# A change to a kernel

A Trainium2 kernel in raw Bass. Each change is traced through the code before it is run; then its result is given, and at the end why.

## The inputs

From the reference program:

~~~python
D_MODEL = 1024
BATCH = 1
SEQ = 1024
DEPTH = 2
SSM_HEADS = 16
SSM_HEAD_DIM = 64
SSM_INNER = SSM_HEADS * SSM_HEAD_DIM
SSM_GROUPS = 2
SSM_STATE = 128
SSM_CONV = 5
SSM_CHUNK = 128
SSM_XBC = SSM_INNER + 2 * SSM_GROUPS * SSM_STATE
POOL_WIDTH = D_MODEL
POOL_WINDOWS = (2, 4, 8, 16)
POOL_GROUP = POOL_WIDTH // len(POOL_WINDOWS)
EVEN_IN = SSM_INNER + SSM_XBC + 2 * SSM_HEADS + POOL_WIDTH
EVEN_MIX = SSM_INNER + POOL_WIDTH
ATT_HEADS = 8
ATT_HEAD_DIM = 64
ATT_BLOCK = 128
REL_BUCKETS = 32
REL_MAX_DIST = 128
FF = 2816
FF_CONV = 3
EPS = 1e-6
N_EVEN = (DEPTH + 1) // 2
N_ODD = DEPTH // 2
kernel_name = 'hybrid_ssd_pool_diffattn_encoder'
~~~

The reference program's inputs, by name, type and shape:

~~~text
x: float32 [1, 1024, 1024]
c: float32 [1, 1024]
norm_g: float32 [2, 4, 1024]
w_ada: float32 [2, 1024, 6144]
b_ada: float32 [2, 6144]
e_w_in: float32 [1, 1024, 3616]
e_conv_w: float32 [1, 5, 1536]
e_conv_b: float32 [1, 1536]
e_dt_bias: float32 [1, 2, 16]
e_a_log: float32 [1, 2, 16]
e_d_skip: float32 [1, 16]
e_ssm_norm: float32 [1, 1024]
e_pool_w: float32 [1, 4, 256, 256]
e_pool_scale: float32 [1, 1024]
e_w_out: float32 [1, 2048, 1024]
o_w_qkv: float32 [1, 1024, 3072]
o_lam_q1: float32 [1, 64]
o_lam_k1: float32 [1, 64]
o_lam_q2: float32 [1, 64]
o_lam_k2: float32 [1, 64]
o_subln: float32 [1, 128]
o_w_o: float32 [1, 1024, 1024]
rel_table: float32 [32, 8]
f_w_up: float32 [2, 1024, 5632]
f_conv_w: float32 [2, 3, 2816]
f_conv_b: float32 [2, 2816]
f_w_down: float32 [2, 2816, 1024]
~~~

## The kernel

This version passes the check below. Parts that the changes do not touch are left out, as marked.

~~~python
from contextlib import ExitStack
import numpy as np
import concourse.bass as bass
from concourse import mybir
P = 128
SEQ = 1024
D = 1024
KT = D // P
CH = SEQ // P
HALF = 512
SSM_HEADS, SSM_HEAD_DIM, SSM_GROUPS, SSM_STATE = 16, 64, 2, 128
HPG = SSM_HEADS // SSM_GROUPS
SSM_XBC = 1024 + 2 * SSM_GROUPS * SSM_STATE
POOL_WINDOWS = (2, 4, 8, 16)
ATT_HEADS, ATT_DH = 8, 64
FF = 2816
EPS = 1e-6
LAM_INIT = 0.8 - 0.6 * float(np.exp(-0.3))
MASKED = -float(2 ** 100)
STRIP = 2048 - P
# ... lines 21 to 24 left out
ds = bass.ds
P_BADA, P_C, P_SSMN, P_PSC, P_SUBLN = 0, 96, 104, 112, 120
P_NG, P_CW = 0, 64
P_FCW, P_FCB, P_CB = 0, 66, 110
U_DT, U_U, U_XS, U_Z = 0, 1, 9, 21
# ... lines 30 to 38 stand in the diff
        base = (nc.sbuf_base + 31) // 32 * 32
        KB = 1024
        def at(name, kb, shape, dt=F32):
            return nc.alloc_sbuf_tensor_at(name, shape, dt, offset=base + int(kb * KB))
        def sem(name):
            return ctx.enter_context(nc.semaphore(name))
# ... lines 45 to 57 left out
        frow = at("bias_rows", AR + 34, [ATT_HEADS, 2048])
        relt = at("rel_table", AR + 42, [32, ATT_HEADS])
        xbc = at("xbc_T", AR, [P, 12, SEQ])
        ada_w = at("ada_w", AR + 48, [P, 2, 8, 256])
        ada_w0 = at("ada_w_first", 32, [P, ADA_START // 2, 8, 512])
        CPW = 1028
        cp = at("conv_in", AR + 64, [P, 2, CPW])
        ca = at("conv_acc", AR + 72.25, [P, 2, SEQ])
# ... lines 66 to 73 left out
        MS = AR + 82
        ident = at("ident", MS, [P, P])
        ones = at("ones", MS + 0.5, [P, P])
        par = at("params", MS + 1, [P, 4, P])
# ... lines 78 to 82 left out
        eps = at("eps", MS + 3.8125, [P, 8])
        lamv = at("lam_v", MS + 3.875, [P, 8])
        credit = at("credit", MS + 4, [P, 8])
        ada_r = [at("ada_part0", AR + 80.25, [P, 256]), at("ada_part1", MS + 4.25, [P, 256])]
        nlam = at("neg_lam", MS + 3.9375, [P, 8])
        pG = ctx.enter_context(nc.psum_tensor("psum_gemm", [P, 2, 1024], F32))
        pM = ctx.enter_context(nc.psum_tensor("psum_misc", [P, 2, 1024], F32))
# ... lines 90 to 94 left out
        o_dram = scratch("o_scratch", [ATT_HEADS, P, SEQ])
        dt_dram = scratch("dt_scratch", [32, SEQ])
        f_dram = scratch("bias_scratch", [ATT_HEADS, 2048])
        skew_dram = scratch("skew_scratch", [ATT_HEADS, P, STRIP])
        s_phase = sem("phase_done")
        s_loaded = [sem("w_loaded0"), sem("w_loaded1")]
        s_hi, s_lo, s_used = sem("w_hi_done"), sem("w_lo_done"), sem("w_used")
        s_par, s_xin = sem("params_loaded"), [sem("x_loaded0"), sem("x_loaded1")]
# ... lines 103 to 109 stand in the diff
        s_adaF = [sem(f"ada_first_loaded{n}") for n in range(4)]
        s_adaL, s_mods = [sem("ada_loaded0"), sem("ada_loaded1")], sem("mods_done")
        s_adaP, s_adaV, s_apc, s_avc = (sem("ada_batch_pool"), sem("ada_batch_dve"), sem("ada_step_pool"),
                                        sem("ada_step_dve"))
        s_red = sem("ada_part_summed")
# ... lines 115 to 121 left out
        s_evin = [sem("inproj_evacuated0"), sem("inproj_evacuated1")]
        s_win, s_edge, s_pg = sem("window_sums"), sem("edges_done"), sem("pool_g_done")
        s_ypm, s_ype = sem("yp_product"), sem("yp_evacuated")
        s_yps = [sem("yp_saved0"), sem("yp_saved1")]
        s_dts = sem("dt_saved")
        s_cch, s_conv, s_silu = sem("conv_step"), sem("conv_done"), sem("silu_done")
        s_zs = [sem("z_saved0"), sem("z_saved1")]
        s_init = sem("pads_zeroed")
        def unit_src(w, kt0, nk, c0, cw):
            return w.rearrange("(k p) n -> p k n", p=P)[:, ds(kt0, nk), ds(c0, cw)]
        def load_unit(sp, u0, i, src):
            s, nk = u0 % 2, src.shape[1]
            if u0 >= 2:
                sp.wait_ge(s_lo, u0 - 1 + 2 * i)
            sp.dma_start(w_raw[:, s, :].rearrange("p (k c) -> p k c", k=nk), src).then_inc(s_loaded[s], 16)
        def split_hi(act, u0, i=0):
            s = u0 % 2
            act.wait_ge(s_loaded[s], 16 * (u0 // 2 + 1) + 16 * i)
            if u0 >= 2:
                act.wait_ge(s_used, u0 - 1 + 2 * i)
            act.activation(w_hi[:, s], w_raw[:, s], ACT.Copy).then_inc(s_hi, 1)
        def split_lo(dve, u0, i=0):
            s = u0 % 2
            dve.wait_ge(s_hi, u0 + 1 + 2 * i)
            dve.tensor_tensor(w_lo[:, s], w_raw[:, s], w_hi[:, s].bitcast(F32), ALU.subtract).then_inc(s_lo, 1)
# ... lines 147 to 167 left out
        add_p = [sum({"x": 0, "O": 0, "X": 1}[c] for c in KIND[:e]) for e in range(10)]
        add_v = [sum({"x": KT - 1, "O": KT - 1, "X": 4}[c] for c in KIND[:e]) for e in range(10)]
        splits = [sum(KIND[f] in "xX" or f == 1 for f in range(e)) for e in range(10)]
# ... lines 171 to 177 left out
        def o_square_dve(dve, e, k):
# ... lines 179 to 181 left out
            dve.tensor_tensor(sq_sum[:], sq_sum[:], sq[:, k % 2], ALU.add).then_inc(s_addV, 1)
# ... lines 183 to 186 left out
        def add_squares(eng, e, dst, src, added):
            eng.wait_ge(s_sq, KT * e + max(dst, src) + 1)
            eng.tensor_tensor(O[:, dst], O[:, dst], O[:, src], ALU.add).then_inc(added, 1)
        def sums_pe(pe, tile, first=True, last=True):
            for c in range(CH):
                mm = pe.matmul(pM[:, 1, c:c + 1], tile[:, c * P:(c + 1) * P], ones[:, 0:1],
# ... lines 193 to 197 left out
        def rows_pe(pe, e):
            pe.wait_ge(s_rs, e + 1)
            for c in range(CH):
                last = pe.matmul(pM[:, rows_slot(e), c * P:(c + 1) * P], rs[:, c:c + 1].to_broadcast([P, P]), ident[:],
                                 start=True, stop=True)
            last.then_inc(s_R, 1)
        def std_act(act, e):
            act.wait_ge(s_squ, e + 1)
            act.activation(std[:, 0:8], pM[:, 1, 0:8], ACT.Sqrt, bias=eps[:, 0:1], scale=1.0 / D).then_inc(s_std, 1)
# ... lines 207 to 209 left out
        def scale_dve(dve, e, src, a):
            dve.wait_ge(s_R, e + 1)
            for k in range(KT):
                dve.scalar_tensor_tensor(O[:, k], src[:, k], a(k), pM[:, rows_slot(e)], ALU.mult, ALU.mult).then_inc(s_t1, 1)
                yield k
        RES_POOL = (0, 3, 6)
        def res_p(e, k):
            return len(RES_POOL) * (e // 2 - 1) + RES_POOL.index(k) + 1
        def res_v(e, k):
            return (KT - len(RES_POOL)) * (e // 2 - 1) + k - sum(p < k for p in RES_POOL) + 1
        def residual(who, eng, e, g):
# ... lines 221 to 231 left out
            elif who == "act":
# ... lines 233 to 236 left out
            elif who == "dve":
                rstd_dve(eng, e)
                for k in scale_dve(eng, e, O, g):
                    if k not in RES_POOL:
                        eng.wait_ge(s_t1, KT * e + k + 1)
                        eng.tensor_tensor(X[:, k], X[:, k], O[:, k], ALU.add).then_inc(s_resV, 1)
# ... lines 243 to 249 left out
            else:
                for k in RES_POOL:
                    eng.wait_ge(s_t1, KT * e + k + 1)
                    eng.tensor_tensor(X[:, k], X[:, k], O[:, k], ALU.add).then_inc(s_resP, 1)
                    if k == 0 and not last:
                        add_squares(eng, e + 1, 0, 1, s_addP)
        def norm(who, eng, e, src, a, b, between=None):
            between = between or (lambda eng: None)
            n = splits[e]
            def lo(k, done):
# ... lines 260 to 262 left out
                if b and who == "dve":
                    i = eng.scalar_tensor_tensor(Hl[:, k], O[:, k], b(k), Hh[:, k].bitcast(F32), ALU.add, ALU.subtract)
# ... lines 265 to 270 left out
            elif who == "act":
                std_act(eng, e)
                between(eng)
                for k in range(KT):
                    eng.wait_ge(s_t1, KT * e + k + 1)
                    if b:
                        eng.activation(Hh[:, k], O[:, k], ACT.Identity, bias=b(k)).then_inc(s_nh, 1)
                        if 1 <= k <= LO_POOL:
                            eng.wait_ge(s_nh, KT * n + k)
                            eng.activation(O[:, k - 1], O[:, k - 1], ACT.Identity, bias=b(k - 1)).then_inc(s_nt, 1)
                    else:
                        eng.activation(Hh[:, k], O[:, k], ACT.Copy).then_inc(s_nh, 1)
            elif who == "dve":
# ... lines 284 to 303 left out
                    also(k)
            return wait
        def a_of(n):
            return lambda k: coef[:, n, k:k + 1]
# ... lines 308 to 328 stand in the diff
            n = 7 * (ada_owner(b)[1] - 1)
            for k in range(KT):
                c = cs_c[:, k:k + 1]
                if k:
                    dve.wait_ge(s_avc, n + k)
                if k == KT - 1 and b >= 2:
                    dve.wait_ge(s_red, b - 1)
                if k == 0:
                    dve.tensor_scalar(w[:, 0], w[:, 0], c, None, ALU.mult).then_inc(s_avc, 1)
                elif k < KT - 1:
# ... lines 339 to 347 stand in the diff
            pool.tensor_tensor(w[:, 0:4], w[:, 0:4], w[:, 4:8], ALU.add).then_inc(s_apc, 1)
            pool.wait_ge(s_apc, n + 2)
            pool.tensor_tensor(w[:, 0:2], w[:, 0:2], w[:, 2:4], ALU.add).then_inc(s_apc, 1)
            pool.wait_ge(s_apc, n + 3)
# ... lines 352 to 370 stand in the diff
        w_out = io["e_w_out"][0]
        def pool_tile(j):
            return 2 * (3 - j // 2) + j % 2
        def in_cols(u):
            if u < U_U:
                return 1024 + SSM_XBC + 32 - P
            if u < U_XS:
                return 1024 + SSM_XBC + 32 + pool_tile(u - U_U) * P
            if u < U_Z:
                return 1024 + (u - U_XS) * P
            return (u - U_Z) * P
        def ada_of(u):
# ... lines 383 to 392 stand in the diff
            n_par = 0
            def prow(tile, r0, ap):
                nonlocal n_par
                sp.dma_start(rows[r0:r0 + ap.shape[0], tile, :], ap).then_inc(s_par, 16)
# ... lines 397 to 403 left out
            prow(1, P_CW, io["e_conv_w"][0].rearrange("j (r c) -> (j r) c", c=P))
            prow(2, P_FCW, io["f_conv_w"][0].rearrange("j (r c) -> (j r) c", c=P))
            prow(2, P_FCB, io["f_conv_b"].rearrange("l (r c) -> (l r) c", c=P))
            prow(2, P_CB, io["e_conv_b"].rearrange("a (r c) -> (a r) c", c=P))
# ... lines 408 to 417 left out
            for n in range(ADA_START // 2):
                if n == 3:
                    for u in range(2):
                        load_unit(sp, u, 0, unit_src(w_in, 0, 8, in_cols(u), P))
                sp.dma_start(ada_w0[:, n], unit_src(io["w_ada"][0], 0, 8, n * 512, 512)).then_inc(s_adaF[n], 16)
            sp.wait_ge(s_xC, KT)
            sp.wait_ge(s_fs, 16)
            sp.dma_start(pool_w[:], io["e_pool_w"][0].rearrange("g (k p) d -> p (g k) d", p=P)).then_inc(s_pconst, 16)
            sp.dma_start(edge[:], io["pool_edge"].rearrange("(o g) e -> o g e", o=1).to_broadcast([P, 4, 16])
                         ).then_inc(s_pconst, 16)
            load_unit(sp, 2, 0, unit_src(w_in, 0, 8, in_cols(2), P))
            sp.wait_ge(s_nlV, KT - LO_POOL)
            sp.wait_ge(s_nlP, LO_POOL)
            for u in range(0, U_OUTB):
                if 3 <= u + 3 < U_OUTB:
                    load_unit(sp, u + 3, 0, unit_src(w_in, 0, 8, in_cols(u + 3), P))
                for b in ada_of(u + 1) if u + 1 < U_OUTB else ():
                    ada_load(sp, b)
            stream_rest(sp)
        def stream_rest(sp):
            def pairs(u0, n, src):
                with sp.Fori(0, n // 2) as i:
                    for s in range(2):
                        load_unit(sp, u0 + s, i, src(2 * i + s))
            pairs(U_OUTB, 8, lambda j: unit_src(w_out, 8, 8, j * P, P))
            pairs(U_OUTA, 8, lambda j: unit_src(w_out, 0, 8, j * P, P))
            ffn_stream(sp, 0, U_FFN0)
            wq = io["o_w_qkv"][0]
            for v in range(3 * ATT_HEADS):
                if v == 2:
                    sp.wait_ge(s_resV, res_v(4, KT - 1))
                    sp.wait_ge(s_resP, res_p(4, RES_POOL[-1]))
                    sp.dma_start(x_dram.rearrange("k p s -> p k s"), X[:]).then_inc(s_xsp, 16)
                h, j = v // 3, v % 3
                load_unit(sp, U_ATT + v, 0, unit_src(wq, 0, 8, (h + 8 * (1, 0, 2)[j]) * P, P))
            for j in range(8):
# ... lines 454 to 457 left out
                load_unit(sp, U_WO + j, 0, unit_src(io["o_w_o"][0], 0, 8, j * P, P))
            ffn_stream(sp, 1, U_FFN1)
        def ffn_stream(sp, layer, u0):
            wu, wd = io["f_w_up"][layer], io["f_w_down"][layer]
            with sp.Fori(0, 5) as i:
                for j in range(12):
                    u = u0 + j
                    s = u % 2
                    sp.wait_ge(s_lo, u - 1 + 12 * i)
                    if j < 8:
                        src = unit_src(wu, 0, 8, (j % 2) * FF + (j // 2) * P + i * 512, P)
                    else:
                        src = unit_src(wd, i * 4, 4, (j - 8) * 256, 256)
                    sp.dma_start(w_raw[:, s, :].rearrange("p (k c) -> p k c", k=src.shape[1]), src
                                 ).then_inc(s_loaded[s], 16)
            for j in range(4):
                load_unit(sp, u0 + 60 + j, 0, unit_src(wu, 0, 8, (j % 2) * FF + (20 + j // 2) * P, P))
            for j in range(2):
# ... lines 476 to 483 stand in the diff
            pool.affine_select(out=ident[:], in_=ident[:], compare_op=ALU.not_equal, fill=1.0, base=0,
                               pattern=[[-1, P]], channel_multiplier=1).then_inc(s_ident, 1)
            pool.wait_ge(s_fc, 4)
            pool.dma_start(f_dram, frow[:]).then_inc(s_fs, 16)
            pool.wait_ge(s_cs, 1)
            for b in ADA_POOL:
                ada_pool(pool, b)
# ... lines 491 to 498 stand in the diff
            last.then_inc(s_parT, 1)
            pe.wait_ge(s_lam, 1)
            pe.matmul(pG[:, 0, 0:2], ones[0:64, :], lamv[0:64, 4:6], start=True, stop=True).then_inc(s_f, 1)
# ... lines 502 to 521 left out
        def setup_act(act):
            act.wait_ge(s_parC, 4)
            act.activation(cs_c[:], par[:, 0, P_C:P_C + 8], ACT.Silu).then_inc(s_cs, 1)
# ... lines 525 to 527 left out
        def setup_dve(dve):
            dve.wait_ge(s_parT, 1)
            for t in range(4):
                dve.tensor_copy(par[:, t, 0:PR[t]], pM[:, 0, t * P:t * P + PR[t]]).then_inc(s_parC, 1)
# ... lines 532 to 535 left out
            dve.scalar_tensor_tensor(nlam[:, 0:1], nlam[:, 2:3], -LAM_INIT, nlam[:, 1:2], ALU.add, ALU.subtract
                                     ).then_inc(s_lam, 1)
            dve.wait_ge(s_parC, 4)
            dve.tensor_scalar(nlam[:, 4:5], par[:, 0, P_SUBLN:P_SUBLN + 1], 1.0 - LAM_INIT, None, ALU.mult
# ... lines 540 to 551 left out
            ada_dve(dve, ADA_DVE[0])
        def ada_direct_pe(pe, b):
            w = ada_src(pe, b)
            for m in range(2):
                for k in range(KT):
                    last = pe.matmul(pM[:, 1, 512 + 2 * b + m:513 + 2 * b + m], w[:, k, m * P:(m + 1) * P], cs_c[:, k:k + 1],
                                     start=(k == 0), stop=(k == KT - 1), skip_group_check=True)
            last.then_inc(s_red, 1)
        def ada_first_pe(pe):
            for b in range(2, ADA_START):
                if b in ADA_PE:
                    ada_direct_pe(pe, b)
                else:
                    ada_pe(pe, b)
        def first_split_act(act):
            split_hi(act, 0)
            split_hi(act, 1)
        def first_mods_dve(dve):
            ada_dve(dve, ADA_DVE[1])
            for u in range(2):
                split_lo(dve, u)
            ada_dve(dve, ADA_DVE[2])
            dve.wait_ge(s_red, ADA_START)
            dve.wait_ge(s_parC, 4)
            dve.tensor_tensor(mods[:, 0:16], pM[:, 1, 512:528], par[:, 0, 0:16], ALU.add).then_inc(s_mods, 1)
# ... lines 577 to 579 left out
        def scale_coef(dve, layer, half):
            m = mods[:, layer * 48 + half * 24 + 8:layer * 48 + half * 24 + 16]
            g = par[:, 1, P_NG + layer * 32 + half * 16:P_NG + layer * 32 + half * 16 + 8]
            dve.scalar_tensor_tensor(coef[:, layer * 4 + half * 2], m, 1.0, g, ALU.add, ALU.mult).then_inc(s_small, 1)
        def gate_coef(dve, layer, half):
            m = mods[:, layer * 48 + half * 24 + 16:layer * 48 + half * 24 + 24]
            g = par[:, 1, P_NG + layer * 32 + half * 16 + 8:P_NG + layer * 32 + half * 16 + 16]
            dve.tensor_tensor(coef[:, layer * 4 + half * 2 + 1], m, g, ALU.mult).then_inc(s_small, 1)
        def ev_in_wait(pe, q, i=0):
# ... lines 589 to 597 stand in the diff
                g = 3 - n
                for m in range(2):
                    for n in range(2):
                        q = 4 * (3 - g) + 2 * m + n
                        if q >= 3:
                            pe.wait_ge(s_ype, q - 2)
                        for k in range(2):
                            last = pe.matmul(pM[:, (q % 3) // 2, (q % 3) % 2 * HALF:(q % 3) % 2 * HALF + HALF],
# ... lines 606 to 608 left out
            def sums_of(u):
                def hook(k):
                    if k == 4:
                        for b in ada_of(u):
                            ada_pe(pe, b)
                return hook
            pe.wait_ge(s_fc, 4)
            unit(0, hook=normed(pe, 0))
            for u in range(1, U_XS):
                unit(u, hook=sums_of(u - 1))
                if u == 3:
                    pe.wait_ge(s_pconst, 32)
# ... lines 621 to 640 stand in the diff
            act.wait_ge(s_used, 1)
            act.activation(dt_row[96:128, :], pG[96:128, 0, :], ACT.Copy).then_inc(s_evin[0], 1)
            split_hi(act, 2)
            def yp_evac(q):
                g, m, n = 3 - q // 4, (q // 2) % 2, q % 2
                act.wait_ge(s_ypm, q + 1)
                if q >= 4 and n == 0:
                    act.wait_ge(s_yps[m], 16 * (q // 4))
                act.activation(ca[:, m, n * HALF:(n + 1) * HALF],
                               pM[:, (q % 3) // 2, (q % 3) % 2 * HALF:(q % 3) % 2 * HALF + HALF], ACT.Copy,
                               scale=par[:, 0, P_PSC + 2 * g + m:P_PSC + 2 * g + m + 1]).then_inc(s_ype, 1)
            act.wait_ge(s_init, 4)
# ... lines 653 to 684 stand in the diff
                dve.memset(up[:, s, 8 + SEQ:UPW], 0.0).then_inc(s_init, 1)
                dve.memset(cp[:, s, 0:2], 0.0).then_inc(s_init, 1)
                dve.memset(cp[:, s, 2 + SEQ:CPW], 0.0).then_inc(s_init, 1)
            dve.wait_ge(s_init, 8)
            split_lo(dve, 2)
            dve.wait_ge(s_pconst, 32)
            e = 0
            adds = 0
            for j in range(8):
# ... lines 694 to 699 stand in the diff
                dve.tensor_tensor(w[:, s, 8:16], w[:, s, 8:16], edge[:, g, 0:8], ALU.mult).then_inc(s_edge, 1)
                dve.tensor_tensor(w[:, s, SEQ:SEQ + 8], w[:, s, SEQ:SEQ + 8], edge[:, g, 8:16], ALU.mult
                                  ).then_inc(s_edge, 1)
                e += 2
                dve.wait_ge(s_edge, e)
                if j >= 2:
# ... lines 706 to 733 stand in the diff
            for l in range(2):
                for h in range(2):
                    if (l, h) != (0, 0):
# ... lines 737 to 745 stand in the diff
            adds = 0
            for j in range(8):
                u, s, g = U_U + j, j % 2, 3 - j // 2
                pool.wait_ge(s_evin[u % 2], u // 2 + 1)
                if j >= 2:
                    pool.wait_ge(s_pg, j - 1)
                for lv, (src, dst, off, lo, hi) in enumerate(((up, ta, None, 1, 1040), (ta, tb, 1, 2, 1039),
# ... lines 753 to 756 left out
                        pool.wait_ge(s_win, adds)
                    pool.tensor_tensor(dst[:, s, lo:hi], src[:, s, l:l + n], src[:, s, r:r + n], ALU.add
                                       ).then_inc(s_win, 1)
                    adds += 1
# ... lines 761 to 769 stand in the diff
                pool.dma_start(z_dram[j], cp[:, j % 2, 0:SEQ]).then_inc(s_zs[j % 2], 16)
            for s in range(2):
                pool.wait_ge(s_zs[s], 64)
                pool.wait_ge(s_yps[s], 64)
            pool.wait_ge(s_dts, 16)
        def yp_save(pool, n):
            for m in range(2):
                pool.wait_ge(s_ype, 4 * n + 2 * m + 2)
                pool.dma_start(yp_dram[2 * (3 - n) + m], ca[:, m]).then_inc(s_yps[m], 16)
# ... lines 779 to 785 left out
        def split_O_act(act, n):
            for k in range(KT):
                if k in (0, LOAD_A):
                    act.wait_ge(s_ypl[k > 0], 16 * (n + 1))
                act.activation(Hh[:, k], O[:, k], ACT.Copy).then_inc(s_oh, 1)
# ... lines 791 to 794 left out
        def gemm8_pe(pe, u0, ev, k_wait=None):
            def body(i, s):
                pe.wait_ge(s_lo, u0 + s + 1 + 2 * i)
                gemm_tile(pe, u0 + s, pG[:, s], rh=Hh, rl=Hl, k_wait=k_wait if i is first else None
                          ).then_inc(s_used, 1)
# ... lines 800 to 802 left out
            with pe.Fori(1, 4) as i:
# ... lines 804 to 806 left out
        def outb_pe(pe):
            gemm8_pe(pe, U_OUTB, s_evb, lambda k: pe.wait_ge(s_ol, k + 1))
        def outb_act(act):
            split_O_act(act, 0)
            act.wait_ge(s_ol, KT)
            for j in range(8):
                act.wait_ge(s_used, U_OUTB + j + 1)
                if j >= 2:
                    act.wait_ge(s_accs[j % 2], 16 * (j // 2))
                act.activation(O[:, j % 2], pG[:, j % 2], ACT.Copy).then_inc(s_evb, 1)
                split_hi(act, U_OUTB + j + 2)
        def outb_dve(dve):
            split_O_dve(dve, 0)
            for j in range(8):
                split_lo(dve, U_OUTB + j + 2)
# ... lines 822 to 906 left out
        def ssd1_pe(pe):
# ... lines 908 to 921 left out
            for c in range(CH):
                for g in range(2):
                    o = (c % 4) * 256 + g * P
                    last = pe.transpose(pM[:, c // 4, o:o + P], xbc[:, 8 + g, c * P:(c + 1) * P], ident[:])
# ... lines 926 to 932 left out
            pe.matmul(pG[:, 0, 512:768], ones[:], aS[:], start=True, stop=True).then_inc(s_cs2, 1)
            pe.wait_ge(s_bc, 2)
            for g in range(2):
                for c in range(CH):
                    cc = slice(c * P, (c + 1) * P)
                    last = pe.matmul(pM[:, g, cc], xbc[:, 8 + g, cc], xbc[:, 10 + g, cc], start=True, stop=True)
# ... lines 939 to 943 left out
        def ssd1_act(act):
            for c in range(CH):
                act.wait_ge(s_xst[c % 2], c // 2 + 1)
                act.activation(xS[:, c], pG[:, c % 2], ACT.Copy).then_inc(s_xsc[c % 2], 1)
                if c == 4:
                    act.wait_ge(s_sp, 2)
                    act.activation(sp_[:, 2], sp_[:, 1], ACT.Exp, scale=-1.0).then_inc(s_spe, 1)
# ... lines 951 to 955 left out
            for g in range(2):
                act.wait_ge(s_bt, g + 3)
                act.activation(Gm[:, g], pM[:, g], ACT.Copy)
            act.wait_ge(s_cs2, 2)
            act.activation(T2[0:32, :], pG[0:32, 1], ACT.Copy).then_inc(s_T2h, 1)
        def ssd1_dve(dve):
# ... lines 962 to 969 left out
            then(dve.tensor_tensor(v3, pM[:, 0, 0:256].rearrange("p (c h) -> p c h", c=CH),
                                   dtb[:].rearrange("p (o h) -> p o h", o=1).to_broadcast([P, CH, 32]), ALU.add))
            then(dve.scalar_tensor_tensor(ax, v, -1.0, v, ALU.mult, ALU.max))
            dve.wait_ge(s_spe, 1)
            then(dve.tensor_scalar(d, e, 2.0, None, ALU.add))
# ... lines 975 to 978 left out
            for k in (13, 11, 9, 7, 5, 3):
                then(dve.scalar_tensor_tensor(p, p, 1.0 / k, z2, ALU.add, ALU.mult))
            then(dve.scalar_tensor_tensor(p, p, 1.0, z, ALU.add, ALU.mult))
            then(dve.tensor_scalar(r, v, 0.0, None, ALU.max))
            then(dve.scalar_tensor_tensor(dtS[:].rearrange("p c h -> p (c h)"), p, 2.0, r, ALU.mult, ALU.add))
# ... lines 984 to 988 left out
            for h in range(2):
                dve.tensor_copy(BS[:, 4 * h:4 * h + 4].rearrange("p c n -> p (c n)"), pM[:, h]).then_inc(s_bc, 1)
# ... lines 991 to 1008 left out
        def diag_pe(pe):
            def y_of(h):
# ... lines 1011 to 1013 left out
                ps = pM[:, (h % 4) // 2, (h % 2) * HALF:(h % 2) * HALF + HALF]
# ... lines 1015 to 1035 left out
        def diag_act(act):
            for h in range(SSM_HEADS):
                for d in range(2):
# ... lines 1039 to 1041 left out
                    for c in range(CH):
                        last = act.activation(E_[:, h % 2, d, c * P:(c + 1) * P], pG[:, d, c * P:(c + 1) * P], ACT.Exp,
                                              bias=csb[:, c, 16 * d + h:16 * d + h + 1])
                    last.then_inc(s_exp, 1)
        def by_chunk(ap):
            return ap.rearrange("p (c q) -> p c q", c=CH)
# ... lines 1048 to 1053 stand in the diff
                pool.tensor_tensor(e, e, dt_of(0, h), ALU.mult).then_inc(s_xd, 1)
        def diag_dve(dve):
            def evac(h):
                dve.wait_ge(s_y, h + 1)
                ps = pM[:, (h % 4) // 2, (h % 2) * HALF:(h % 2) * HALF + HALF].rearrange("p (c q) -> p c q", c=CH)
                dve.scalar_tensor_tensor(yS[:, :, h * 64:(h + 1) * 64], xS[:, :, h * 64:(h + 1) * 64],
                                         dskip[:, h:h + 1], ps, ALU.mult, ALU.add).then_inc(s_yev, 1)
            for h in range(SSM_HEADS):
# ... lines 1062 to 1068 left out
                dve.tensor_tensor(E_[:, h % 2, 1], E_[:, h % 2, 1], E_[:, h % 2, 0], ALU.add).then_inc(s_sum, 1)
# ... lines 1070 to 1079 left out
        def off_pe(pe):
            for t in range(CH):
                for d in range(2):
                    c = t if d == 0 else CH - 1 - t
                    if t >= 1:
# ... lines 1085 to 1087 left out
                        for g in range(2):
                            last = pe.matmul(pM[:, d, g * HALF:(g + 1) * HALF], xbc[:, 10 + g, c * P:(c + 1) * P],
# ... lines 1090 to 1097 left out
        def off_pool(pool):
            n = [0]
            def acc(t, d):
# ... lines 1101 to 1104 left out
                pool.tensor_tensor(yS[:, c], yS[:, c], tmp[:, d], ALU.add).then_inc(s_yacc, 1)
# ... lines 1106 to 1117 left out
        def off_dve(dve):
            for t in range(CH):
                for d in range(2):
                    c = t if d == 0 else CH - 1 - t
                    if t >= 1:
# ... lines 1123 to 1125 left out
                        dve.tensor_tensor(as_heads(tmp[:, d]), as_heads(pM[:, d]), heads_of(offE, c, d), ALU.mult
                                          ).then_inc(s_tmp[d], 1)
                    if 1 <= t < CH - 1:
# ... lines 1129 to 1133 left out
                        dve.tensor_tensor(st[:, d], st[:, d], pG[:, d], ALU.add).then_inc(s_st[d], 1)
                    elif t == 0:
# ... lines 1136 to 1162 left out
        def outa_act(act):
            def ready(j):
                act.wait_ge(s_used, U_OUTA + j + 1)
                split_hi(act, U_OUTA + j + 2)
                act.wait_ge(s_eva, j + 1)
            o_squares_act(act, 2, ready)
        def outa_dve(dve):
            dve.wait_ge(s_acl, 16)
            for j in range(8):
                dve.wait_ge(s_used, U_OUTA + j + 1)
                dve.tensor_tensor(O[:, j], pG[:, j % 2], acc_in[:, j], ALU.add).then_inc(s_eva, 1)
                split_lo(dve, U_OUTA + j + 2)
# ... lines 1175 to 1185 left out
        def ffn_pe(pe, L, u0):
            def up(t, uu, i):
                n = 22 * L + t
                pe.wait_ge(s_lo, uu + 1 + 12 * i)
                pe.wait_ge(s_gev, n + 1 + 4 * i)
                kw = normed(pe, 3 + 4 * L) if t == 0 else None
                gemm_tile(pe, uu, pG[:, 0], rh=Hh, rl=Hl, k_wait=kw).then_inc(s_used, 1)
                pe.wait_ge(s_lo, uu + 2 + 12 * i)
                pe.wait_ge(s_vev, n + 1 + 4 * i)
                gemm_tile(pe, uu + 1, pG[:, 1], rh=Hh, rl=Hl).then_inc(s_used, 1)
            def down(j, uu, i, nk, cw, base_t):
                nm = cw // P
                pe.wait_ge(s_lo, uu + 1 + 12 * i)
                for m in range(nm):
# ... lines 1200 to 1203 left out
                    last.then_inc(s_used if m == nm - 1 else s_dn, 1)
# ... lines 1205 to 1213 left out
        def ffn_act(act, L, u0):
            def up(t, slot, uu, i):
                n = 22 * L + t
                act.wait_ge(s_used, uu + 1 + 12 * i)
                act.activation(gp[:, 1:1 + SEQ], pG[:, 0], ACT.Copy).then_inc(s_gev, 1)
                nxt(uu + 2, i)
                act.wait_ge(s_fconv, n + 1 + 4 * i)
                act.activation(gc[:], gc[:], ACT.Silu).then_inc(s_fsilu, 1)
                nxt(uu + 3, i)
                act.wait_ge(s_vev, n + 2 + 4 * i)
                act.activation(act_h[:, slot], gc[:], ACT.Copy).then_inc(s_ah, 1)
            def nxt(u, i):
                if u < U_END:
                    s = u % 2
                    act.wait_ge(s_loaded[s], 16 * (u // 2 + 1) + 96 * i)
                    act.wait_ge(s_used, u - 1 + 12 * i)
                    act.activation(w_hi[:, s], w_raw[:, s], ACT.Copy).then_inc(s_hi, 1)
# ... lines 1231 to 1238 left out
            def ready(k):
                if k in (4, 0):
                    act.wait_ge(s_used, u0 + 65 + k // 4)
# ... lines 1242 to 1244 left out
        def ffn_dve(dve, L, u0):
            def nxt(u, i):
                if u < U_END:
                    s = u % 2
                    dve.wait_ge(s_hi, u + 1 + 12 * i)
                    dve.tensor_tensor(w_lo[:, s], w_raw[:, s], w_hi[:, s].bitcast(F32), ALU.subtract).then_inc(s_lo, 1)
            def up(t, slot, uu, i):
# ... lines 1252 to 1256 left out
                dve.tensor_scalar(gc[:], gp[:, 0:SEQ], cw[:, ds(P_FCW + t + 4 * i, 1)],
                                  par[:, 2, ds(P_FCB + n + 4 * i, 1)], ALU.mult, ALU.add).then_inc(s_fch, 1)
                dve.wait_ge(s_fch, 2 * n + 1 + 8 * i)
                dve.scalar_tensor_tensor(gc[:], gp[:, 1:1 + SEQ], cw[:, ds(P_FCW + 22 + t + 4 * i, 1)], gc[:],
                                         ALU.mult, ALU.add).then_inc(s_fch, 1)
                dve.wait_ge(s_fch, 2 * n + 2 + 8 * i)
                dve.scalar_tensor_tensor(gc[:], gp[:, 2:2 + SEQ], cw[:, ds(P_FCW + 44 + t + 4 * i, 1)], gc[:],
                                         ALU.mult, ALU.add).then_inc(s_fconv, 1)
                nxt(uu + 2, i)
                dve.wait_ge(s_fsilu, n + 1 + 4 * i)
                dve.wait_ge(s_used, uu + 2 + 12 * i)
# ... lines 1268 to 1271 left out
            def down(j, uu, i, cw, base_t, base_dn, squares=False):
                nm = cw // P
                for m in range(nm):
                    t = j * nm + m
                    if m == nm - 1:
                        dve.wait_ge(s_used, uu + 1 + 12 * i)
# ... lines 1278 to 1280 left out
                    dve.tensor_tensor(O[:, t], O[:, t], pM[:, t % 2], ALU.add).then_inc(s_dev[t % 2], 1)
# ... lines 1282 to 1348 left out
        def group_done(eng, h, j, n):
            if n == 0:
                eng.wait_ge(s_half, 3 * h + j + 1)
            else:
                eng.wait_ge(s_used, U_ATT + 3 * h + j + 1)
        def att_pe(pe):
            last_T = [None]
            def mms(h, j, n, i0, i1):
# ... lines 1357 to 1363 left out
                if i1 == 24:
                    mm.then_inc(s_half if n == 0 else s_used, 1)
            def piece(lo, hi):
                while lo < hi:
# ... lines 1368 to 1370 left out
                    if i0 == 0:
                        if n == 0:
                            pe.wait_ge(s_lo, U_ATT + 3 * h + j + 1)
# ... lines 1374 to 1420 left out
            pe.wait_ge(s_lo, U_ATT + 2)
# ... lines 1422 to 1427 left out
            pe.wait_ge(s_lo, U_ATT + 3)
# ... lines 1429 to 1451 left out
        def att_act(act):
# ... lines 1453 to 1457 left out
            def v_copy(h, n):
# ... lines 1459 to 1463 left out
                act.activation(v_t[:, n * HALF:(n + 1) * HALF], bank(h, 2, n), ACT.Copy).then_inc(s_vt, 1)
            def next_w(u):
                act.wait_ge(s_used, u - 1)
# ... lines 1467 to 1474 left out
            def a_hi(g):
# ... lines 1476 to 1478 left out
                act.activation(aT[:, g % 2, 0], pG[:, 1].rearrange("p (c q) -> p c q", c=CH), ACT.Copy).then_inc(s_aTh, 1)
# ... lines 1480 to 1490 left out
            def o_std(h):
                act.wait_ge(s_osq, CH * (h + 1))
                act.activation(o_sd[:, h % 2], o_ss[:, h % 2], ACT.Sqrt, bias=eps[:, 0:1], scale=1.0 / P).then_inc(s_osd, 1)
# ... lines 1494 to 1499 left out
            def o_copy(h):
                act.wait_ge(s_oT, h + 1)
                act.activation(v_t[:], pG[:, 1], ACT.Copy, scale=nlam[:, 4:5]).then_inc(s_oe, 1)
# ... lines 1503 to 1541 left out
        def o_hi(act, k):
            act.wait_ge(s_ord[k == 6], 16)
            act.activation(Hh[:, k], o_raw[:, k], ACT.Copy).then_inc(s_oh, 1)
        def att_dve(dve):
# ... lines 1546 to 1580 left out
            def o_sum(g):
# ... lines 1582 to 1585 left out
                dve.scalar_tensor_tensor(o_t[:, h % 2, b], pG[:, 0, 256 * i:256 * i + P], inv[:, g % 8, 0:1], o_p[:, i],
                                         ALU.mult, ALU.add).then_inc(s_on, 1)
# ... lines 1588 to 1629 left out
        def att_pool(pool):
            def load_strip(h):
                if h >= 2:
                    pool.wait_ge(s_add, 2 * CH * (h - 1))
                pool.dma_start(strip[h % 2][:], skew_dram[h]).then_inc(s_strip2[h % 2], 16)
            pool.wait_ge(s_fs, 32)
            load_strip(0)
            load_strip(1)
            for h in range(ATT_HEADS):
# ... lines 1639 to 1648 left out
                if h == 5:
                    pool.wait_ge(s_used, U_WO)
# ... lines 1651 to 1657 left out
        def wo_pe(pe):
            pe.wait_ge(s_add, 2 * NB)
            def unit(j, ks):
                if ks[0] == 0:
                    pe.wait_ge(s_lo, U_WO + j + 1)
                    if j >= 2:
                        pe.wait_ge(s_evo, j - 1)
                return gemm_tile(pe, U_WO + j, pM[:, j % 2], rh=Hh, rl=Hl, ks=ks,
                                 k_wait=(lambda k: pe.wait_ge(s_ol, KT + k + 1)) if j == 0 else None)
            unit(0, range(0, LAST))
            pe.wait_ge(s_of, ATT_HEADS)
# ... lines 1669 to 1672 left out
            unit(0, range(LAST, KT)).then_inc(s_used, 1)
            for j in range(1, 8):
                unit(j, range(KT)).then_inc(s_used, 1)
        def wo_act(act):
            act.wait_ge(s_oT, ATT_HEADS)
            act.activation(Hh[:, LAST], pG[:, 1], ACT.Copy, scale=nlam[:, 4:5]).then_inc(s_oh, 1)
            def ready(j):
                act.wait_ge(s_used, U_WO + j + 1)
# ... lines 1681 to 1683 left out
        def wo_dve(dve):
# ... lines 1685 to 1687 left out
            for j in range(8):
                dve.wait_ge(s_used, U_WO + j + 1)
                dve.tensor_copy(O[:, j], pM[:, j % 2]).then_inc(s_evo, 1)
# ... lines 1691 to 1788 left out
def kernel(**inputs):
# ... lines 1790 to 1793 left out
    for name, a in [(n, inputs[n]) for n in _INS] + list(shape_tables().items()):
        a = np.ascontiguousarray(a)
        arrays[f"in_{name}"] = a
        io[name] = nc.dram_tensor(f"in_{name}", a.shape, mybir.dt.from_np(a.dtype), kind="ExternalInput").ap()
# ... lines 1798 to 1801 left out
~~~

## The check

Each version is built for the chip and then run in the instruction-level simulator with its race detector on. The run must end, and the outputs must be finite and agree with the reference within bounds. A version can fail by a data race, a semaphore race, a deadlock, NaN or inf, wrong values, a read of memory that it has not written, or a refusal by the build. The simulator fills memory that was never written with NaN and refuses most reads of bytes that still belong to an earlier tile.

## Change 1, to the kernel above

~~~diff
--- before.py
+++ after.py
@@ -30,9 +30,9 @@
 U_OUTB, U_OUTA = 29, 37
 U_FFN0, U_ATT, U_WO, U_FFN1 = 45, 111, 135, 143
 U_END = 209
-ADA_START, ADA_XS, ADA_Z, ADA_END = 8, 20, 32, 48
+ADA_START, ADA_XS, ADA_Z, ADA_END = 8, 24, 32, 48
 ADA_PE, ADA_POOL, ADA_DVE = (0, 1, 4), (2, 6), (3, 5, 7)
-ADA_IN_U = (1, 1, 1, 2, 2, 2, 2, 1)
+ADA_IN_XS = (1, 1, 0, 1, 1, 0, 1, 1, 0, 1, 1, 0)
 def build(nc, io, out):
     ctx = ExitStack()
     with ctx:
@@ -103,7 +103,8 @@
         s_atl, s_lam, s_f, s_fc, s_fs, s_strip = (sem("att_tables_loaded"), sem("lambda_steps"), sem("bias_rows_done"),
                                                   sem("bias_rows_copied"), sem("bias_saved"), sem("strip_loaded"))
         s_lexp = sem("lambda_exp")
-        s_ident, s_ones = sem("ident_done"), sem("ones_done")
+        s_ident = sem("pool_constants_done")
+        s_tap = sem("conv_first_tap")
         s_parT, s_parC = sem("params_transposed"), sem("params_copied")
         s_cs = sem("silu_c_done")
         s_xT, s_xC = sem("x_transposed"), sem("x_copied")
@@ -308,21 +309,16 @@
         def mod_of(layer, which):
             return lambda k: mods[:, layer * 48 + which * 8 + k:layer * 48 + which * 8 + k + 1]
         def ada_owner(b):
-            nv, npl = len(ADA_DVE), len(ADA_POOL)
+            if b in ADA_POOL:
+                return s_adaP, ADA_POOL.index(b) + 1
             if b < ADA_START:
-                if b in ADA_POOL:
-                    return s_adaP, ADA_POOL.index(b) + 1
                 return s_adaV, ADA_DVE.index(b) + 1
-            if b < ADA_XS:
-                return s_adaV, nv + b - ADA_START + 1
-            if b < ADA_Z:
-                return s_adaP, npl + b - ADA_XS + 1
-            return s_adaV, nv + ADA_XS - ADA_START + b - ADA_Z + 1
-        def ada_src(eng, b, i=0, per=0):
+            return s_adaV, len(ADA_DVE) + b - ADA_START + 1
+        def ada_src(eng, b):
             if b < ADA_START:
                 eng.wait_ge(s_adaF[b // 2], 16)
                 return ada_w0[:, b // 2, :, (b % 2) * 256:(b % 2) * 256 + 256]
-            eng.wait_ge(s_adaL[b % 2], 16 * ((b - ADA_START) // 2 + 1) + 8 * per * i)
+            eng.wait_ge(s_adaL[b % 2], 16 * ((b - ADA_START) // 2 + 1))
             return ada_w[:, b % 2]
         def ada_dve(dve, b):
             w = ada_src(dve, b)
@@ -339,9 +335,9 @@
                     dve.scalar_tensor_tensor(w[:, 0], w[:, k], c, w[:, 0], ALU.mult, ALU.add).then_inc(s_avc, 1)
                 else:
                     dve.scalar_tensor_tensor(ada_r[b % 2][:], w[:, k], c, w[:, 0], ALU.mult, ALU.add).then_inc(s_adaV, 1)
-        def ada_pool(pool, b, i=0, per=0):
-            w = ada_src(pool, b, i, per)
-            n = 3 * (ada_owner(b)[1] - 1) + 3 * per * i
+        def ada_pool(pool, b):
+            w = ada_src(pool, b)
+            n = 3 * (ada_owner(b)[1] - 1)
             c = cs_c[:].rearrange("p (k o) -> p k o", o=1).to_broadcast([P, KT, 256])
             pool.tensor_tensor(w, w, c, ALU.mult).then_inc(s_apc, 1)
             pool.wait_ge(s_apc, n + 1)
@@ -352,19 +348,17 @@
             if b == ADA_POOL[0]:
                 pool.wait_ge(s_addV, KT - 1)
             if b >= 2:
-                pool.wait_ge(s_red, b - 1 + per * i)
+                pool.wait_ge(s_red, b - 1)
             pool.tensor_tensor(ada_r[b % 2][:], w[:, 0], w[:, 1], ALU.add).then_inc(s_adaP, 1)
-        def ada_pe(pe, b, i=0, per=0):
-            owner, n = ada_owner(b + per)
-            pe.wait_ge(owner, n - per + per * i)
+        def ada_pe(pe, b):
+            pe.wait_ge(*ada_owner(b))
             for m in range(2):
-                last = pe.matmul(pM[:, 1, ds(512 + 2 * b + m + per * 2 * i, 1)], ada_r[b % 2][:, m * P:(m + 1) * P],
+                last = pe.matmul(pM[:, 1, 512 + 2 * b + m:513 + 2 * b + m], ada_r[b % 2][:, m * P:(m + 1) * P],
                                  ones[:, 0:1], start=True, stop=True)
             last.then_inc(s_red, 1)
-        def ada_load(sp, b, i=0, per=0):
+        def ada_load(sp, b):
             if b >= ADA_START + 2:
-                owner, n = ada_owner(b - 2)
-                sp.wait_ge(owner, n + per * i)
+                sp.wait_ge(*ada_owner(b - 2))
             l, c = divmod(b * 256, 6 * D)
             sp.dma_start(ada_w[:, b % 2], unit_src(io["w_ada"][l], 0, 8, c, 256)).then_inc(s_adaL[b % 2], 16)
         w_in = io["e_w_in"][0]
@@ -383,10 +377,10 @@
             if u < U_U:
                 return []
             if u < U_XS:
-                b = ADA_START + sum(ADA_IN_U[:u - U_U])
-                return list(range(b, b + ADA_IN_U[u - U_U]))
+                return [ADA_START + 2 * (u - U_U), ADA_START + 2 * (u - U_U) + 1]
             if u < U_Z:
-                return [ADA_XS + u - U_XS]
+                b = ADA_XS + sum(ADA_IN_XS[:u - U_XS])
+                return list(range(b, b + ADA_IN_XS[u - U_XS]))
             return [ADA_Z + 2 * (u - U_Z), ADA_Z + 2 * (u - U_Z) + 1]
         block = ctx.enter_context(nc.Block())
         def sp_program(sp):
@@ -476,8 +470,8 @@
                 load_unit(sp, u0 + 64 + j, 0, unit_src(wd, 20, 2, j * 512, 512))
         def setup_pool(pool):
             pool.memset(ident[:], 0.0).then_inc(s_ident, 1)
-            pool.memset(ones[:], 1.0).then_inc(s_ones, 1)
-            pool.memset(eps[:], EPS).then_inc(s_ones, 1)
+            pool.memset(ones[:], 1.0).then_inc(s_ident, 1)
+            pool.memset(eps[:], EPS).then_inc(s_ident, 1)
             for n, first in enumerate((s_gev, s_vev, s_dev[0], s_dev[1])):
                 pool.memset(credit[:, n:n + 1], 0.0).then_inc(first, 1)
             pool.wait_ge(s_ident, 1)
@@ -491,8 +485,7 @@
             pool.wait_ge(s_small, 1)
         PR = (121, 124, 122, 66)
         def setup_pe(pe):
-            pe.wait_ge(s_ident, 2)
-            pe.wait_ge(s_ones, 2)
+            pe.wait_ge(s_ident, 4)
             pe.wait_ge(s_par, 16 * 11)
             for t in range(4):
                 last = pe.transpose(pM[:, 0, t * P:t * P + PR[t]], rows[0:PR[t], t, :], ident[0:PR[t], 0:PR[t]])
@@ -589,9 +582,9 @@
             if q >= 2:
                 pe.wait_ge(s_evin[q % 2], q // 2 + i)
         def inproj_pe(pe):
-            def unit(u, i=0, hook=None):
-                pe.wait_ge(s_lo, u + 1 + 2 * i)
-                ev_in_wait(pe, u, i)
+            def unit(u, hook=None):
+                pe.wait_ge(s_lo, u + 1)
+                ev_in_wait(pe, u)
                 gemm_tile(pe, u, pG[:, u % 2], rh=Hh, rl=Hl, k_wait=hook).then_inc(s_used, 1)
             def pool_product(n):
                 pe.wait_ge(s_pg, 2 * (n + 1))
@@ -621,20 +614,8 @@
                 if u >= 3 and u % 2 == 1:
                     pool_product((u - 3) // 2)
             pool_product(3)
-            for s in range(2):
-                unit(U_XS + s, hook=sums_of(U_XS + s - 1))
-            with pe.Fori(1, 6) as i:
-                for s in range(2):
-                    unit(U_XS + s, i, lambda k: ada_pe(pe, ADA_XS - 1 + s, i, 2) if k == 4 else None)
-            for s in range(2):
-                unit(U_Z + s, hook=sums_of(U_Z + s - 1))
-            with pe.Fori(1, 4) as i:
-                for s in range(2):
-                    def hook(k):
-                        if k == 4:
-                            for n in range(2):
-                                ada_pe(pe, ADA_Z - 2 + 2 * s + n, i, 4)
-                    unit(U_Z + s, i, hook)
+            for u in range(U_XS, U_OUTB):
+                unit(u, hook=sums_of(u - 1))
             for b in ada_of(U_OUTB - 1):
                 ada_pe(pe, b)
         def inproj_act(act):
@@ -653,32 +634,42 @@
             for j in range(8):
                 u = U_U + j
                 act.wait_ge(s_used, u + 1)
+                split_hi(act, u + 2)
                 if j >= 2:
                     act.wait_ge(s_pg, j - 1)
                 act.activation(up[:, j % 2, 8:8 + SEQ], pG[:, u % 2], ACT.Copy).then_inc(s_evin[u % 2], 1)
-                split_hi(act, u + 2)
                 if u >= 3 and u % 2 == 1:
                     for q in range(4):
                         yp_evac(4 * ((u - 3) // 2) + q)
             for q in range(4):
                 yp_evac(12 + q)
-            with act.Fori(0, 6) as i:
-                for s in range(2):
-                    u = U_XS + s
-                    act.wait_ge(s_used, u + 1 + 2 * i)
-                    act.activation(cp[:, s, 2:2 + SEQ], pG[:, u % 2], ACT.Copy).then_inc(s_evin[u % 2], 1)
-                    split_hi(act, u + 2, i)
-                    act.wait_ge(s_conv, s + 1 + 2 * i)
-                    act.activation(xbc[:, ds(2 * i + s, 1), :], ca[:, s:s + 1, :], ACT.Silu).then_inc(s_silu, 1)
-            act.wait_ge(s_conv, 12)
+            def silu(j):
+                act.wait_ge(s_conv, j + 1)
+                act.activation(xbc[:, j], ca[:, j % 2], ACT.Silu).then_inc(s_silu, 1)
+            for j in range(12):
+                u, s = U_XS + j, j % 2
+                act.wait_ge(s_used, u + 1)
+                split_hi(act, u + 2)
+                act.activation(cp[:, s, 2:2 + SEQ], pG[:, u % 2], ACT.Copy).then_inc(s_evin[u % 2], 1)
+                act.wait_ge(s_evin[u % 2], u // 2 + 1)
+                if j >= 2:
+                    act.wait_ge(s_silu, j - 1)
+                else:
+                    act.wait_ge(s_yps[s], 64)
+                act.activation(ca[:, s], cp[:, s, 0:SEQ], ACT.Identity, bias=par[:, 2, P_CB + j:P_CB + j + 1],
+                               scale=par[:, 1, P_CW + j:P_CW + j + 1]).then_inc(s_tap, 1)
+                if j:
+                    silu(j - 1)
             for j in range(8):
                 u = U_Z + j
                 s = j % 2
                 act.wait_ge(s_used, u + 1)
+                split_hi(act, u + 2)
+                if j == 0:
+                    silu(11)
                 if j >= 2:
                     act.wait_ge(s_zs[s], 16 * (j // 2))
                 act.activation(cp[:, s, 0:SEQ], pG[:, u % 2], ACT.Silu).then_inc(s_evin[u % 2], 1)
-                split_hi(act, u + 2)
         def inproj_dve(dve):
             for s in range(2):
                 dve.memset(up[:, s, 0:8], 0.0).then_inc(s_init, 1)
@@ -694,6 +685,7 @@
                 u, s, g = U_U + j, j % 2, 3 - j // 2
                 adds += g + 1
                 w = (ta, tb)[g % 2]
+                split_lo(dve, u + 2)
                 for b in ada_of(u):
                     ada_dve(dve, b)
                 dve.wait_ge(s_win, adds)
@@ -706,28 +698,21 @@
                     dve.wait_ge(s_ypm, 4 * (j // 2))
                 dve.scalar_tensor_tensor(pg[:, s], w[:, s, 8:8 + SEQ], 1.0 / POOL_WINDOWS[g],
                                          up[:, s, 8:8 + SEQ], ALU.mult, ALU.subtract).then_inc(s_pg, 1)
+            for j in range(12):
+                u, s = U_XS + j, j % 2
                 split_lo(dve, u + 2)
-            dve.wait_ge(s_yps[0], 64)
-            dve.wait_ge(s_yps[1], 64)
-            with dve.Fori(0, 6) as i:
-                for s in range(2):
-                    u = U_XS + s
-                    dve.wait_ge(s_evin[u % 2], u // 2 + 1 + i)
-                    for k in range(5):
-                        w = par[:, 1, ds(P_CW + k * 12 + s + 2 * i, 1)]
-                        o, x_ = ca[:, s], cp[:, s, k:k + SEQ]
-                        if k == 0:
-                            dve.tensor_scalar(o, x_, w, par[:, 2, ds(P_CB + s + 2 * i, 1)], ALU.mult, ALU.add
-                                              ).then_inc(s_cch, 1)
-                        else:
-                            dve.wait_ge(s_cch, 4 * s + k + 8 * i)
-                            dve.scalar_tensor_tensor(o, x_, w, o, ALU.mult, ALU.add
-                                                     ).then_inc(s_cch if k < 4 else s_conv, 1)
-                    split_lo(dve, u + 2, i)
+                dve.wait_ge(s_tap, j + 1)
+                for k in range(1, 5):
+                    if k > 1:
+                        dve.wait_ge(s_cch, 3 * j + k - 1)
+                    dve.scalar_tensor_tensor(ca[:, s], cp[:, s, k:k + SEQ], par[:, 1, P_CW + k * 12 + j:P_CW + k * 12 + j + 1],
+                                             ca[:, s], ALU.mult, ALU.add).then_inc(s_cch if k < 4 else s_conv, 1)
+                for b in ada_of(u):
+                    ada_dve(dve, b)
             for j in range(8):
+                split_lo(dve, U_Z + j + 2)
                 for b in ada_of(U_Z + j):
                     ada_dve(dve, b)
-                split_lo(dve, U_Z + j + 2)
             dve.wait_ge(s_red, ADA_END)
             dve.tensor_tensor(mods[:, 16:96], pM[:, 1, 528:608], par[:, 0, 16:96], ALU.add).then_inc(s_mods, 1)
             dve.wait_ge(s_mods, 2)
@@ -737,9 +722,6 @@
                         scale_coef(dve, l, h)
                     gate_coef(dve, l, h)
         def inproj_pool(pool):
-            pool.wait_ge(s_fs, 16)
-            skew = bass.AP(tensor=f_dram.tensor, offset=P - 1, ap=[[2048, ATT_HEADS], [-1, P], [1, STRIP]])
-            pool.dma_start(skew_dram, skew).then_inc(s_fs, 16)
             pool.wait_ge(s_init, 8)
             pool.wait_ge(s_evin[0], 1)
             pool.dma_start(dt_dram, dt_row[96:128, :]).then_inc(s_dts, 16)
@@ -761,9 +743,6 @@
                 if u >= 3 and u % 2 == 1:
                     yp_save(pool, (u - 3) // 2)
             yp_save(pool, 3)
-            with pool.Fori(0, 6) as i:
-                for s in range(2):
-                    ada_pool(pool, ADA_XS + s, i, 2)
             for j in range(8):
                 u = U_Z + j
                 pool.wait_ge(s_evin[u % 2], u // 2 + 1)
@@ -1048,6 +1027,9 @@
         def dt_of(d, h):
             return dtS[:, :, 16 * d + h:16 * d + h + 1].to_broadcast([P, CH, P])
         def diag_pool(pool):
+            pool.wait_ge(s_fs, 16)
+            skew = bass.AP(tensor=f_dram.tensor, offset=P - 1, ap=[[2048, ATT_HEADS], [-1, P], [1, STRIP]])
+            pool.dma_start(skew_dram, skew).then_inc(s_fs, 16)
             for h in range(SSM_HEADS):
                 pool.wait_ge(s_exp, 2 * h + 1)
                 e = by_chunk(E_[:, h % 2, 0])
~~~

### Trace

1. The diff in order, without judgement.
   - Constants: `ADA_XS` 20→24. `ADA_IN_U` goes and `ADA_IN_XS` comes, with sum 8.
   - Semaphores: `s_ones` folds into `s_ident`; new `s_tap`.
   - `ada_owner`, `ada_src`, `ada_pool`, `ada_pe`, `ada_load`: loop arguments go, and every batch from 8 on belongs to DVE (`s_adaV`).
   - `ada_of`: two batches per pool unit, 0 or 1 per XS unit, two per Z unit.
   - `setup_pool`/`setup_pe`: `s_ident` counts to 4.
   - `inproj_pe`: hardware loops unrolled, `hook=sums_of(u - 1)`.
   - `inproj_act`: `split_hi` moves ahead of the evacuation; ACT makes conv tap 0 into `ca`; Silu runs one tile late.
   - `inproj_dve`: `split_lo(u + 2)` moves ahead of the ada work; taps 1 to 4 with `s_cch`; waits on `s_yps` go.
   - `inproj_pool`/`diag_pool`: the skew DMA moves later; Pool's XS batches go.

2. Batch indices. Units 1..8 give 8+2(u-1): 8,9 up to 22,23. Units 9..20 give 24,25,-,26,27,-,28,29,-,30,31,-. Units 21..28 give 32,33 up to 46,47. All of 8..47 appear once, ending at `ADA_END` = 48. Owner values on `s_adaV` are 3+b-8+1, so b=8 is 4 and b=47 is 43, in DVE's execution order. `ada_dve` uses n = 7*(owner-1), and k=0..6 increment `s_avc` seven times per batch, so the counts agree.

3. `s_ident`: memsets of `ident`, `ones` and `eps` give 1, 2, 3 and the affine_select gives 4. Could `pool.wait_ge(s_ident, 1)` be met by the `ones` memset? The Trainium skill's GPSIMD page has each core finish its share of one instruction before starting the next, and an instruction complete only when all eight cores are done, so `ident` completes first. `pe.wait_ge(s_ident, 4)` covers all four. Closed.

4. Conv tap 0 on ACT. Tile j writes `cp[:, s, 2:2 + SEQ]`. The DVE reads of `cp` by tile j-2 must be over: iteration j-1 ran `silu(j - 2)`, which waits for `s_conv` ≥ j-1. The tap reads `cp` after `s_evin[u % 2]` ≥ u//2+1; for u=9 that is 5, from units 1,3,5,7,9. Pads of slot 1 are memsets 7 and 8 of `s_init`, while ACT waits only for 4. However, DVE waits for 8 before `split_lo(dve, 2)`, PE unit 2 waits for that split, and ACT waits for `s_used`, so the pads are ordered too.

5. `ca` reuse. j=0 and 1 wait for `s_yps[s]` 64, four saves each. From j=2, `s_silu` ≥ j-1 means `silu(j - 2)` has finished reading. The first write to `xbc` is `silu(0)` in iteration 1, after both `s_yps` waits, so dropping DVE's two waits loses no order there. The tap's bias column P_CB+j is at most 121 of 122 and P_CW+48+11 = 123 of 124. Identity with a per-partition scale and bias is one affine on ScalarE. Closed.

6. `s_cch`: tile j increments at k=1,2,3 and waits 3j+1, 3j+2, 3j+3 before k=2,3,4; k=4 increments `s_conv`. `s_tap` ≥ j+1 precedes k=1. Counts agree.

7. Skew DMA: `s_fs` reaches 16 from `f_dram` and 32 from the skew; `att_pool` waits for 32 after `diag_pool` on the same queue. Removing Pool's early `s_fs` wait: Pool's first window sum waits for unit 1's evacuation, which follows `split_hi(act, 2)`, whose load SP issues after `sp.wait_ge(s_fs, 16)`. No order is lost that the printed lines need.

8. Does PE wait correctly on ada batches early on? Unit 2 at k=4 needs batches 8,9, which DVE computes at j=0 after `split_lo(3)`. That needs unit 1 used and load 3, issued at SP u=0 before the ada loads of unit 1. DVE at u=2 needs `s_red` ≥ 9 and 10, from PE unit 2, which `split_lo(4)` already awaited. At u=9, batch 24 needs `s_red` ≥ 23, given by unit 9. These run on.

9. Does the new order `split_lo` then `ada_dve` agree with SP's order in a middle trip? SP at u loads `u + 3`, then the batches of `ada_of(u + 1)`. DVE at u=22 does `split_lo(24)`, then batches 34,35. Load 24 is issued at SP u=21, after u=20 loaded 32,33, which wait for owners 30,31 (units 18,19). So DVE's first action is reachable. The pattern holds because the load of u+2 sits at SP iteration u-1, before batches that need DVE's iteration u.

10. Last trips, where `3 <= u + 3 < U_OUTB` fails. With `U_OUTB` = 29, SP's last load in the loop is unit 28, at u=25.
    - SP u=26: no unit load; `ada_of(27)` = 44,45, waiting for batches 42,43.
    - SP u=27: no unit load; `ada_of(28)` = 46,47. `ada_load(46)` waits `sp.wait_ge(*ada_owner(b - 2))`: batch 44, `s_adaV` ≥ 40.
    - SP u=28: nothing, since `u + 1 < U_OUTB` fails.
    - Only then `stream_rest`, whose `pairs(U_OUTB, 8, ...)` issues load 29.

11. DVE at Z iteration j=6, u=27: first `split_lo(dve, U_Z + j + 2)`, which is unit 29. It waits for `s_hi` ≥ 30. ACT at j=6 runs `split_hi(act, u + 2)` for unit 29, which waits for `s_loaded[1]` ≥ 16*(14+1) = 240. Slot 1 has received units 1,3,...,27, fourteen loads, so 224. The fifteenth is load 29.

12. Could anything break the circle?
    - Load 29 stands behind `ada_load(46)` in SP's program, and SP stops at its wait.
    - That wait needs `s_adaV` ≥ 40, incremented only by the last step of `ada_dve(44)`. DVE runs it after `split_lo(29)`; batch 43 left the count at 39.
    - `s_hi` stands at 29 after units 0..28, and only splits raise it.
    - No other printed instruction loads `w_raw` at this point.
    
    The old order ran `ada_dve(44)` and `ada_dve(45)` before `split_lo(29)`, which let SP through. The same circle does not exist at j=5, since load 28 was issued at SP u=25.

13. Weighing. The riskiest new accesses, ACT's writes to `cp` and `ca`, are closed by `s_conv`, `s_silu` and `s_yps`. The fault is the cycle at unit 27: SP waits for batch 44, DVE waits for the high split of unit 29, ACT waits for load 29, and SP has not issued it. It does not depend on timing, and no earlier fault was found. The forecast is that the kernel stops near the end of the input projection, in deadlock.

Verdict before the run: it deadlocks (chance of passing: 3 in 100).

### Result

The version deadlocked.

~~~text
DeadlockException: Deadlock detected!
simulate(): machine quiescent with 48 timeline(s) still parked — deadlock:
  core 0 I-10636: parked on SemWait { wait: SyncWait { sync_type: semaphore, id: 102, ant_name: Some("w_loaded1"), wait_mode: sem_ge_imm, wait_value: Some(240), wait_reg: None }, receive_overhead_ns: 4 }
  core 0 I-13702: parked on SemWait { wait: SyncWait { sync_type: semaphore, id: 103, ant_name: Some("w_hi_done"), wait_mode: sem_ge_imm, wait_value: Some(30), wait_reg: None }, receive_overhead_ns: 7 }
  core 0 I-16505: parked on SemWait { wait: SyncWait { sync_type: semaphore, id: 152, ant_name: Some("inproj_evacuated1"), wait_mode: sem_ge_imm, wait_value: Some(14), wait_reg: None }, receive_overhead_ns: 8 }
[cut]
~~~

## Trying a fix

Steps 10 to 12 found this fault. `w_loaded1` at 240 is ACT's wait for load 29, `w_hi_done` at 30 is DVE's in `split_lo(29)`, and `inproj_evacuated1` at 14 is a wait for unit 27's evacuation. The rest is cut. DVE must finish batches 44 and 45 first.

~~~diff
--- before.py
+++ after.py
@@ -711,7 +711,10 @@
                     ada_dve(dve, b)
             for j in range(8):
-                split_lo(dve, U_Z + j + 2)
+                if U_Z + j + 2 != U_OUTB:
+                    split_lo(dve, U_Z + j + 2)
                 for b in ada_of(U_Z + j):
                     ada_dve(dve, b)
+                if U_Z + j + 2 == U_OUTB:
+                    split_lo(dve, U_Z + j + 2)
             dve.wait_ge(s_red, ADA_END)
             dve.tensor_tensor(mods[:, 16:96], pM[:, 1, 528:608], par[:, 0, 16:96], ALU.add).then_inc(s_mods, 1)
~~~

At unit 27 DVE needs only batches 44 and 45, already loaded, and `s_red` at 43 and 44, which PE reaches inside unit 27. SP then issues batches 46 and 47 and loads 29 and 30, so `split_lo(30)` may stay ahead at unit 28. No count changes. The remaining risk is a later fault that the deadlock hid, in left-out lines or around the moved skew DMA; the printed waits there agree. Chance of passing: 87 in 100.

The patched version passed the check.

The run confirms the cure, in the simulator and not on a chip: batches 44 and 45 again precede `split_lo(29)`, so SP can reach load 29. The patch cures the cycle by restoring the old order on one trip and adds no wait. It gives up the early low split at unit 27 alone; the other trips and the rest of the change stand. The printed loops show no other place to mend.

## Why change 1 failed

The rule that decides the case comes from the code: an engine may wait for a load only after it has done all the work that SP waits for before issuing that load. The passing kernel issued load 29 equally late, behind `ada_load(46)` and `ada_load(47)`; it was protected by running batches 44 and 45 before the split.

A chip would hang too (not run): the Trainium skill's page on hangs lists unsatisfiable semaphore waits as a cause.

The trace in hindsight. The forecast was right, and by the true cause. Steps 10 to 12 decided it, and they hold. Step 7 rests partly on the left-out order of Pool's programs.

The deadlock alone settled only the cycle. The patched version met no fault in the new conv, `s_ident` or skew code, which fits steps 3 to 7 in the simulator.

To carry over. When a wait for a streamed load is moved ahead of work that the loading queue itself waits for, check on every trip that the load is issued before the queue needs that work, and above all on the last trips, where the prefetch loop stops and the next load sits behind that queue's remaining waits.
